# A change to a kernel

A Trainium2 kernel in raw Bass. Each change is traced through the code before it is run; then its result is given, and at the end why.

## The inputs

From the reference program:

~~~python
D_MODEL = 2048
BATCH = 1
SEQ = 256
DEPTH = 1
MIX_WIDTH = D_MODEL
ATTN_WIDTH = MIX_WIDTH // 2
LRU_WIDTH = MIX_WIDTH - ATTN_WIDTH
HEAD_DIM = 64
N_Q_HEADS = ATTN_WIDTH // HEAD_DIM
N_KV_HEADS = 4
Q_PER_KV = N_Q_HEADS // N_KV_HEADS
WINDOW = 128
BLOCK = 128
ROPE_THETA = 10000.0
LRU_BLOCK = 64
N_LRU_BLOCKS = LRU_WIDTH // LRU_BLOCK
CONV_WIDTH = 4
CONV_PAD_LEFT = 2
CONV_PAD_RIGHT = CONV_WIDTH - 1 - CONV_PAD_LEFT
LRU_C = 8.0
PEER_HEADS = 8
PEER_QDIM = 256
PEER_HALF = PEER_QDIM // 2
N_KEYS = 128
N_EXPERTS = N_KEYS * N_KEYS
PEER_TOPK = 16
PEER_CHUNK = 128
EPS = 1e-6
NEG = -1e30
Q_COLS = N_Q_HEADS * HEAD_DIM
KV_COLS = N_KV_HEADS * HEAD_DIM
IN_COLS = Q_COLS + 2 * KV_COLS + 2 * LRU_WIDTH
DEPTH_2 = 2
N_A_LAYERS = DEPTH_2 // 2
N_B_LAYERS = DEPTH_2 - N_A_LAYERS
SSD_EXPAND = 2
SSD_D_INNER = SSD_EXPAND * D_MODEL
SSD_HEAD_DIM = 64
SSD_N_HEADS = SSD_D_INNER // SSD_HEAD_DIM
SSD_N_GROUPS = 8
SSD_HEADS_PER_GROUP = SSD_N_HEADS // SSD_N_GROUPS
def setup_inputs(seed=0):
    out = dict(first_inputs(seed))
    for name, value in second_inputs(seed + 1).items():
        if name != "x":
            out[name + "_2"] = value
    return out
def setup_inputs(seed=0):
    import zlib
    import numpy as np
    out = dict(_drawn_inputs(seed))
    spreads = {}
    factors = {'sink': 8.0,
     'fwd_ba': 8.0,
     'fwd_bx': 8.0,
     'bwd_ba': 8.0,
     'bwd_bx': 8.0,
     'g_attn_out': 4.927,
     'g_lru_out': 5.356,
     'g_ffn': 8.0,
     'ada_b_2': 6.647,
     'ln_g_2': 3.938,
     'ln_b_2': 4.016,
     'a_conv_b_2': 8.0,
     'a_D_2': 8.0,
     'a_norm_g_2': 8.0}
    for name, (base, spread) in spreads.items():
        noise = np.random.default_rng([zlib.crc32(name.encode()), seed]).standard_normal(out[name].shape)
        drawn = base * np.exp(spread * noise) if base else spread * noise
        out[name] = __import__('jax').numpy.asarray(drawn.astype(out[name].dtype))
    for name, factor in factors.items():
        out[name] = (out[name] * factor).astype(out[name].dtype)
    return out
~~~

## The kernel

This version passes the check below. Parts that the changes do not touch are left out, as marked.

~~~python
from contextlib import ExitStack
import numpy as np
import concourse.bass as bass
from concourse import mybir
ALU = mybir.AluOpType
ACT = mybir.ActivationFunctionType
AX = mybir.AxisListType
F32 = mybir.dt.float32
F32R = mybir.dt.float32r
BF16 = mybir.dt.bfloat16
U32 = mybir.dt.uint32
ds = bass.ds
P = 128
S = 256
TT = S // P
D = 2048
# ... lines 17 to 26 left out
PH = 8
NK = 128
TOPK = 16
QUARTERS = 4
EB = NK // QUARTERS
# ... lines 32 to 64 left out
STREAM = [
# ... lines 66 to 70 left out
FIRST_BODY = {}
BODIES = 0
for _name, _n in STREAM:
    FIRST_BODY[_name] = BODIES
    BODIES += _n
NB = dict(STREAM)
# ... lines 77 to 88 left out
class Chain:
    def __init__(self, eng, sem):
        self.eng, self.sem, self.n = eng, sem, 0
        self.offset = None
    def __call__(self, instruction):
        self.post(instruction)
        self.wait()
    def post(self, instruction):
        instruction.then_inc(self.sem, 1)
        self.n += 1
    def wait(self, back=0):
        n = self.n - back
        self.eng.wait_ge(self.sem, n if self.offset is None else self.offset + n)
# ... lines 102 to 111 left out
def build(nc, a, out):
    ctx = ExitStack()
    with ctx:
# ... lines 115 to 119 left out
        def sem(name):
            if name not in names:
                names[name] = ctx.enter_context(nc.semaphore(name))
            return names[name]
        PS = psum("PS", [P, 8, 512])
        X = sb("X", [P, TT, D])
# ... lines 126 to 190 left out
        hid0 = sb("hid0", [P, EB, S], F32, peer)
        route = ExitStack()
        pqT = sb("pqT", [P, 2 * PH, S], F32, route)
        score = sb("score", [P, TT * 2 * PH, NK], F32, route)
        topv = sb("topv", [P, TT * 2 * PH, TOPK], F32, route)
        topi = sb("topi", [P, TT * 2 * PH, TOPK], U32, route)
        topf = sb("topf", [P, TT * 2 * PH, TOPK], F32, route)
        cand = sb("cand", [P, TT * PH, TOPK, TOPK], F32, route)
# ... lines 199 to 203 left out
        slots = sb("slots", [P, 3, TT * PH, TOPK], F32, route)
# ... lines 205 to 283 left out
        last = ExitStack()
# ... lines 285 to 295 left out
        hi_done, lo_done, tile_used = sem("hi_done"), sem("lo_done"), sem("tile_used")
        stage_hi_done, stage_lo_done = sem("stage_hi_done"), sem("stage_lo_done")
        consts_loaded, x_loaded, params_loaded = sem("consts_loaded"), sem("x_loaded"), sem("params_loaded")
        xt_turned, xt_hi_done, xt_lo_done = sem("xt_turned"), sem("xt_hi_done"), sem("xt_lo_done")
        act_free, dve_free = sem("act_free"), sem("dve_free")
        ACT_BLOCKS = {"gate": 0, "w_pq": 8, "up0": 24, "up1": 56, "up2": 88, "up3": 120, "z": 152, "k2": 184, "q2": 208}
        DVE_BLOCKS = {"rec": 0, "xbc": 8}
# ... lines 303 to 308 stand in the diff
        def one(tensor, i):
            return tensor[:, ds(i, 1), :].rearrange("p a s -> p (a s)")
        def st(first, second, s):
            return (first if s < 2 else second)[:, s % 2, :]
        def rotate(eng, link, tt, src, heads, outs):
            x = src.rearrange("p (h d) -> p h d", d=HD)
            n = heads * 32
            flat = rtmp[:, :, :].rearrange("p a s -> p (a s)")
            tmp = [flat[:, i * n:(i + 1) * n].rearrange("p (h d) -> p h d", d=32) for i in range(4)]
            cos, sin = (cw[:, CW[name] + tt * 32:CW[name] + tt * 32 + 32].unsqueeze(1).to_broadcast([P, heads, 32])
                        for name in ("cos", "sin"))
            link.post(eng.tensor_tensor(tmp[0], x[:, :, 0:32], cos, ALU.mult))
            link.post(eng.tensor_tensor(tmp[1], x[:, :, 32:64], sin, ALU.mult))
            link.post(eng.tensor_tensor(tmp[2], x[:, :, 32:64], cos, ALU.mult))
            link(eng.tensor_tensor(tmp[3], x[:, :, 0:32], sin, ALU.mult))
            for o in outs:
                link.post(eng.tensor_tensor(o[:, :, 0:32], tmp[0], tmp[1], ALU.subtract))
# ... lines 326 to 337 left out
        def _(sp):
            sp.dma_start(X[:, :, :], a["x"]).then_inc(x_loaded, 16)
            sp.dma_start(cc[:, :], a["cc"]).then_inc(consts_loaded, 16)
            sp.dma_start(pc[:, :], a["pc"]).then_inc(params_loaded, 16)
            def weight(name, j, u, half=0):
                first = name == STREAM[0][0] and type(j) is int
                if not first:
                    sp.wait_ge(lo_done, 4 * (j + FIRST_BODY[name]) + u - 3)
                sp.dma_start(raw[:, u, :], tile_source(name, j, u, half)).then_inc(raw_loaded[u], 16)
            for name, n in STREAM:
                if name[:-1] == "down":
                    for half in range(2):
                        with sp.Fori(8 * half, 8 * half + 8) as j:
# ... lines 351 to 353 left out
                if name == "xbc":
                    with sp.Fori(0, 10) as j:
# ... lines 356 to 359 left out
                    with sp.Fori(10, n) as j:
# ... lines 361 to 368 left out
                with sp.Fori(start, n) as j:
                    for u in range(4):
                        weight(name, j, u)
            for tt in range(TT):
                for half in range(2):
                    columns = slice(half * TILE, half * TILE + TILE)
                    sp.wait_ge(sem("out_ready"), 2 * tt + half + 1)
                    sp.dma_start(out[:, tt, columns], X[:, tt, columns]).then_inc(sem("stored"), 16)
            sp.wait_ge(sem("stored"), 64)
        @block.gpsimd
        def _(pool):
# ... lines 380 to 389 left out
            def low(body, u):
                pool.wait_ge(hi_done, 4 * body + u + 1)
                pool.tensor_tensor(w_lo[:, u, :], raw[:, u, :], w_hi[:, u, :].bitcast(F32), ALU.subtract)\
                    .then_inc(lo_done, 1)
            def lows(name, start=0, end=None):
                if start == 0:
                    pool.wait_ge(lo_done, 4 * (FIRST_BODY[name] + 1))
                with pool.Fori(start, end or NB[name]) as j:
                    for u in range(4):
                        low(j + (FIRST_BODY[name] + 1), u)
# ... lines 400 to 406 stand in the diff
                    .then_inc(sem(f"ada_loaded{slot}"), 16)
            def ada_tiles(stage, k, buffer):
                for q in range(3):
                    ada_tile(stage, ADA_SEGMENT[stage], k, q, q, buffer)
            for quarter in range(1, QUARTERS):
                with pool.Fori(0, 16) as k:
                    for slot, segment in enumerate((0, 5)):
                        ada_tile(f"up{quarter}", segment, k, quarter - 1, slot, ada)
                down = f"down{quarter - 1 if quarter < 3 else 3}"
                with pool.Fori(0, 16) as k:
# ... lines 417 to 421 left out
            lows("xbc", 0, 14)
# ... lines 423 to 425 left out
            lows("xbc", 14)
# ... lines 427 to 441 left out
            with pool.Fori(1, 16) as k:
# ... lines 443 to 447 left out
            with pool.Fori(0, 16) as k:
                ada_tiles("kv2", k, ada_k)
            pool.wait_ge(tile_used, 4 * FIRST_BODY["b_out"])
# ... lines 451 to 456 left out
        def _(pe):
# ... lines 458 to 461 left out
            def block_product(name, j, b, o, source=(xt_hi, xt_lo)):
                for h in range(2):
                    u = 2 * b + h
                    pe.wait_ge(lo_done, 4 * j + (4 * FIRST_BODY[name] + u + 1))
                    for k in range(8):
                        w = slice(k * P, k * P + P)
                        last = three(o, w_hi[:, u, w], w_lo[:, u, w],
                                     source[0][:, 8 * h + k, :], source[1][:, 8 * h + k, :],
                                     h == 0 and k == 0, h == 1 and k == 7)
                    last.then_inc(tile_used, 1)
            def channel_blocks(name, free, before):
                with pe.Fori(0, NB[name]) as j:
                    for b in range(2):
                        pe.wait_ge(free, 2 * j + before + b + 1)
                        block_product(name, j, b, PS[:, b, 0:S])
            def turned_blocks(name, free, before, n, between=()):
                for h in range(2):
                    pe.wait_ge(lo_done, 4 * FIRST_BODY[name] + h + 1)
                    for k in range(8):
                        pe.wait_ge(xt_lo_done, KC * n + max(8 * h + k, 8) + 1)
                        w = slice(k * P, k * P + P)
# ... lines 483 to 485 left out
                    last.then_inc(tile_used, 1)
                pe.wait_ge(free, before + 2)
                block_product(name, 0, 1, PS[:, 1, 0:S])
                start = 1
                for end, work in between:
                    if end > start:
                        with pe.Fori(start, end) as j:
                            for b in range(2):
                                pe.wait_ge(free, 2 * j + before + b + 1)
                                block_product(name, j, b, PS[:, b, 0:S])
# ... lines 496 to 507 left out
            def token_columns(tiles, body0, bank0, kpt, after=None, source=(xt_hi, xt_lo)):
                n = 16 // kpt
                for i in range(n):
                    pe.wait_ge(lo_done, tiles + (body0 * 4 + i + 1))
# ... lines 512 to 523 left out
                    last.then_inc(tile_used, 1)
# ... lines 525 to 562 left out
            def gate_block(b):
                if b < 2:
                    pe.wait_ge(sem("q_out"), 2)
                else:
                    pe.wait_ge(act_free, ACT_BLOCKS["gate"] + b + 1)
# ... lines 568 to 580 left out
            def scores(n):
# ... lines 582 to 586 left out
                for i in range(2):
                    for par in range(2):
                        h = slice(64 * par, 64 * par + 64)
# ... lines 590 to 632 left out
            def out_tile(t):
                half, m = t // 16, t % 16
                pe.wait_ge(lo_done, 4 * FIRST_BODY["w_out"] + t + 1)
# ... lines 636 to 638 left out
                for tt in range(TT):
                    for g in range(2):
                        o = PS[:, 4 * half + 2 * tt + g, :]
                        t_, c = slice(tt * P, tt * P + P), slice(g * 512, g * 512 + 512)
# ... lines 643 to 648 left out
                last.then_inc(tile_used, 1)
            pe.wait_ge(act_free, 2 + ACT_BLOCKS["gate"] + 8)
# ... lines 651 to 657 left out
                    last = pe.matmul(PS[:, 4 + c // 2, (c % 2) * S + tt * P:(c % 2) * S + tt * P + P],
                                     yn[:, tt, c * P:c * P + P], diag[:, tt, :], start=True, stop=True)
            last.then_inc(sem("y_turned"), 1)
            for t in range(4, 32):
                out_tile(t)
            pe.wait_ge(sem("x1_done"), 1)
            pe.wait_ge(sem("diag_done"), 3)
# ... lines 665 to 690 stand in the diff
            def spread_parts(n, n_before, r, bank):
                pe.wait_ge(sem("hot_done"), 2 * n + (2 * n_before + 2))
                pe.wait_ge(sem("gates_applied"), n + (n_before + 1))
                for t in range(8):
                    o = PS[:, bank + t // 4, (t % 4) * P:(t % 4) * P + 3 * EB]
                    last = pe.matmul(o, hot1[:, r, t // 2, :, t % 2], hot2_gate[:, r, :, t // 2, :, t % 2],
                                     start=True, stop=True, skip_group_check=True)
                last.then_inc(sem("gates_spread"), 1)
# ... lines 699 to 706 left out
            def up_stage(quarter, n_before):
# ... lines 708 to 710 left out
                def spread_body(j, added=0):
                    for b in range(2):
                        if b and added:
                            pe.wait_ge(sem("peer_added"), added)
                        spread_parts(2 * j + b, n_before, b, 2 + 2 * b)
                        pe.wait_ge(act_free, 2 * j + (ACT_BLOCKS[up] + b + 1))
                        block_product(up, j, b, PS[:, b, 0:S])
# ... lines 718 to 721 left out
                with pe.Fori(1, 15) as j:
                    spread_body(j)
                for b in range(2):
                    spread_parts(30 + b, n_before, b, 2 + 2 * b)
                up_body(up, 15)
            def down_tile(name, j, u, half, start=False, stop=False, last_block=None):
                pe.wait_ge(lo_done, 4 * (j + FIRST_BODY[name]) + u + 1)
                pe.wait_ge(stage_lo_done, 4 * j + (CHUNKS[name] + u + 1))
                for tt in (1, 0):
                    if tt == 0 and last_block:
                        pe.wait_ge(act_free, last_block)
                    for g in range(2):
                        o = PS[:, 4 * half + 2 * tt + g, :]
                        t, c = slice(tt * P, tt * P + P), slice(g * 512, g * 512 + 512)
# ... lines 736 to 741 left out
                last.then_inc(tile_used, 1)
            def down_stage(quarter, n_before, spreading, sums):
# ... lines 744 to 747 left out
                def body(j, half, **at_end):
                    for u in range(4):
                        if spreading and u in ((0, 1) if half == 0 else (1, 3)):
                            b = u if half == 0 else u // 2
                            spread_parts(2 * j + b, n_before, b, 4 - 4 * half + 2 * b)
                        down_tile(down, j, u, half)
                def first_body(half):
                    for u in range(4):
                        if spreading and u in ((0, 1) if half == 0 else (1, 3)):
                            b = u if half == 0 else u // 2
                            pe.wait_ge(sem("peer_added"), 2 * quarter + half)
                            spread_parts(16 * half + b, n_before, b, 4 - 4 * half + 2 * b)
                        last_block = None
                        if half == 0 and u == 0 and quarter < 3:
                            last_block = 2 + ACT_BLOCKS[f"up{quarter + 1}"] + EB
                        down_tile(down, 8 * half, u, half, start=u == 0, last_block=last_block)
                first_body(0)
                if sums:
                    if quarter:
                        pe.wait_ge(sem("peer_added"), 2 * quarter)
                    if spreading:
                        pe.wait_ge(sem("gates_applied"), 2 + n_before + 2)
# ... lines 770 to 772 left out
                with pe.Fori(1, 7) as j:
                    body(j, 0)
                for u in range(4):
                    if spreading and u < 2:
                        spread_parts(14 + u, n_before, u, 4 + 2 * u)
# ... lines 778 to 782 left out
                if spreading:
                    pe.wait_ge(sem("gates_applied"), 2 + n_before + 16)
# ... lines 785 to 853 left out
            for n in range(SHEADS):
# ... lines 855 to 858 left out
                pe.wait_ge(lo_done, 4 * FIRST_BODY["z"] + n + 1)
# ... lines 860 to 864 left out
                last.then_inc(tile_used, 1)
# ... lines 866 to 875 left out
            def norm_tile(i):
                pe.wait_ge(lo_done, 4 * FIRST_BODY["a_out"] + i + 1)
# ... lines 878 to 892 left out
                last.then_inc(tile_used, 1)
# ... lines 894 to 919 left out
            pe.wait_ge(act_free, 2 + ACT_BLOCKS["k2"] + 24)
# ... lines 921 to 945 left out
            def head_scores(h):
                pe.wait_ge(act_free, 2 + ACT_BLOCKS["q2"] + 3 * h + 3)
# ... lines 948 to 983 left out
            for i in range(24):
                h, k = i // 3, i % 3
                pe.wait_ge(act_free, ACT_BLOCKS["q2"] + i + 1)
# ... lines 987 to 995 left out
            def out_tile(i):
                part, pair = OUT_TILES[i]
                pe.wait_ge(lo_done, 4 * FIRST_BODY["b_out"] + i + 1)
# ... lines 999 to 1009 left out
                last.then_inc(tile_used, 1)
            pe.wait_ge(act_free, 2 + ACT_BLOCKS["q2"] + 24)
# ... lines 1012 to 1022 left out
        def _(act):
            def high(body, u, first=False):
                act.wait_ge(raw_loaded[u], 16 * (body + 1))
                if not first:
                    act.wait_ge(tile_used, 4 * body + u - 3)
                act.activation(w_hi[:, u, :], raw[:, u, :], ACT.Copy).then_inc(hi_done, 1)
            def bodies(name, evac=None, start=0, n=None, last=False):
                n = NB[name] if n is None else n
                with act.Fori(start, start + n) as j:
                    for u in range(4):
                        if not last:
                            high(j + FIRST_BODY[name] + 1, u)
                        if evac and u % 2 == 1:
                            act.wait_ge(tile_used, 4 * (j + FIRST_BODY[name]) + u + 1)
                            evac(2 * j + u // 2, u // 2)
# ... lines 1038 to 1058 left out
            act.sem_inc(act_free, 2)
# ... lines 1060 to 1106 left out
            act.wait_ge(tile_used, 4 * f + 12)
# ... lines 1108 to 1112 left out
            for i in range(8):
                high(f + i // 4, i % 4)
# ... lines 1115 to 1119 left out
            act.wait_ge(tile_used, 4 * f + 4)
            act.activation(kvn[:, :, :], PS[:, 0:2, :], ACT.Copy).then_inc(sem("kv_out"), 1)
            def gate_block(b):
                body = FIRST_BODY["gate"] + b // 2
                for u in (2 * (b % 2), 2 * (b % 2) + 1):
                    high(body + 1, u)
                act.wait_ge(tile_used, 4 * body + 2 * (b % 2) + 2)
                act.activation(gateT[:, b, :], PS[:, 2 + b % 2, 0:S], ACT.Copy).then_inc(act_free, 1)
# ... lines 1128 to 1136 left out
            def turned_probs(n):
# ... lines 1138 to 1140 left out
                act.activation(pT[:, :, :].rearrange("p c s -> p (c s)"), PS[:, 4:6, :].rearrange("p b n -> p (b n)"),
                               ACT.Copy).then_inc(sem("pT_done"), 1)
# ... lines 1143 to 1147 left out
            for b in range(8):
                gate_block(b)
                if b == 0:
                    act.wait_ge(sem("qk_turned"), 1)
                    act.activation(qT[:, :, :].rearrange("p c s -> p (c s)"),
                                   PS[:, 4:8, :].rearrange("p b n -> p (b n)"), ACT.Copy).then_inc(sem("qkT_done"), 1)
                    act.activation(kT[:, :, :].rearrange("p c s -> p (c s)"),
                                   PS[:, 0:2, :].rearrange("p b n -> p (b n)"), ACT.Copy).then_inc(sem("qkT_done"), 1)
# ... lines 1156 to 1159 left out
            act.wait_ge(act_free, 2 + ACT_BLOCKS["gate"] + 8)
            flat_gate = gateT[:, :, :].rearrange("p c s -> p (c s)")
            act.activation(flat_gate, flat_gate, ACT.Gelu_apprx_tanh).then_inc(sem("gate_done"), 1)
# ... lines 1163 to 1171 left out
            def recurrent_high(c):
                act.wait_ge(sem("y_lru_done"), c + 1)
                act.activation(y_hi[:, LC + c, :], convT[:, c, :], ACT.Copy).then_inc(sem("y_high"), 1)
# ... lines 1175 to 1183 left out
            def half_squares(tt, half, before=0):
                act.wait_ge(sem("x_half"), before + 2 * half + tt + 1)
                act.activation(PS[:, 2 * tt:2 * tt + 2, :].rearrange("p b n -> p (b n)"),
                               X[:, tt, half * TILE:half * TILE + TILE], ACT.Square,
                               accum_out=stat[:, 14 * half + tt:14 * half + tt + 1]).then_inc(sem("x_squared"), 1)
            for t in range(32):
                high(f + t // 4, t % 4)
                if t == 3:
                    act.wait_ge(sem("y_turned"), 1)
                    for c in range(LC):
                        act.activation(y_hi[:, c, :], PS[:, 4 + c // 2, (c % 2) * S:(c % 2) * S + S], ACT.Copy,
                                       scale=pc[:, PC["g_attn"] + c:PC["g_attn"] + c + 1]).then_inc(sem("y_high"), 1)
                if t in (20, 21):
                    half_squares(t - 20, 0)
            for tt in range(TT):
                half_squares(tt, 1)
            act.wait_ge(sem("sums_added"), 1)
            root(stat[:, 2:4], stat[:, 0:2], 1.0 / D, "eps").then_inc(sem("rms_root"), 1)
# ... lines 1202 to 1225 stand in the diff
            def up_stage(quarter):
                f = FIRST_BODY[f"up{quarter}"]
                def gelu(i, b, body):
                    act.wait_ge(tile_used, 4 * body + 2 * b + 2)
                    act.activation(one(hid[quarter % 2], i), PS[:, b, 0:S], ACT.Gelu_apprx_tanh).then_inc(act_free, 1)
                if quarter > 1:
                    act.wait_ge(stage_lo_done, CHUNKS[f"down{quarter - 2}"] + 2 * EB)
                with act.Fori(0, 15) as j:
                    for u in range(4):
                        high(j + (f + 1), u)
                        if u % 2 == 1:
                            gelu(2 * j + u // 2, u // 2, j + f)
                high(f + 16, 0)
                high(f + 16, 1)
# ... lines 1240 to 1243 left out
                high(f + 16, 2)
                high(f + 16, 3)
                gelu(31, 1, f + 15)
            def down_stage(quarter, more=False):
                f = FIRST_BODY[f"down{quarter}"]
                def body(j, first_chunk):
                    for u in range(4):
                        high(j + (f + 1), u)
                        stage_hid(quarter, first_chunk + u, u)
                with act.Fori(0, 7) as j:
# ... lines 1254 to 1259 left out
                with act.Fori(9 if quarter == 3 else 8, 15) as j:
                    body(j, 4 * j - 28)
                for u in range(4):
                    high(f + 16, u)
# ... lines 1264 to 1286 left out
            def convolved_body(j):
                for u in range(4):
                    high(j + (FIRST_BODY["xbc"] + 1), u)
# ... lines 1290 to 1292 left out
            act.activation(w_dt_hi[:, :, :], w_dt[:, :, :], ACT.Copy).then_inc(sem("w_dt_high"), 1)
# ... lines 1294 to 1298 left out
            with act.Fori(1, 8) as j:
# ... lines 1300 to 1302 left out
            act.activation(dtn[:, :, :].rearrange("p a s -> p (a s)"), PS[:, 3, 0:P], ACT.Copy)
            act.activation(acn[:, :, :].rearrange("p a s -> p (a s)"), PS[:, 3, P:2 * P], ACT.Copy)\
                .then_inc(sem("dtn_done"), 1)
            with act.Fori(8, NB["xbc"]) as j:
# ... lines 1307 to 1324 left out
            for n in range(SHEADS):
# ... lines 1326 to 1329 left out
                if n % 2:
                    b = n // 2
                    act.wait_ge(tile_used, 4 * FIRST_BODY["z"] + n + 1)
                    if b >= 2:
                        act.wait_ge(sem("y_gated"), b - 1)
                    act.activation(zt[:, b % 2, :], PS[:, z_bank[b % 2], 0:S], ACT.Tanh, scale=0.5).then_inc(act_free, 1)
                if k == 3 and g:
                    squares(g - 1, slice(0, 4), 4 * g).then_inc(sem("group_squared"), 1)
# ... lines 1338 to 1340 left out
                if n == 61:
                    act.wait_ge(sem("ssd_normed"), 2)
                    for s in range(2):
                        act.activation(st_hi[:, s, :], xbc[:, s, :], ACT.Copy).then_inc(stage_hi_done, 1)
                if n == 62:
                    squares(SG - 1, slice(0, 2), XC - 2)
            squares(SG - 1, slice(2, 4), XC).then_inc(sem("group_squared"), 1)
            f = FIRST_BODY["a_out"]
            act.wait_ge(tile_used, 4 * f)
            for i in range(4 * NB["a_out"]):
                for c in ((2, 3) if i == 0 else (i + 3,)):
                    if c < XC:
                        act.wait_ge(sem("ssd_normed"), c + 1)
                        act.activation(a_hi[:, c, :], xbc[:, c, :], ACT.Copy).then_inc(stage_hi_done, 1)
# ... lines 1355 to 1371 left out
            bodies("k2", lambda i, b: act.activation(
                one(k2T, i), PS[:, b, 0:S], ACT.Copy).then_inc(act_free, 1))
            f = FIRST_BODY["v2"]
            def values_out(g):
                act.wait_ge(tile_used, 4 * f + 8 * g + 8)
# ... lines 1377 to 1394 left out
            act.wait_ge(tile_used, 4 * f)
# ... lines 1396 to 1398 left out
            def head_query(i):
                act.wait_ge(tile_used, 4 * f + 2 * i + 2)
                if i % 3 == 0 and i:
                    act.wait_ge(sem("head_scored"), i // 3)
                act.activation(q_st[:, i % 3, :], PS[:, i % 2, 0:S], ACT.Copy, scale=float(P) ** -0.5)\
                    .then_inc(act_free, 1)
# ... lines 1405 to 1410 left out
            def head_probs(h):
# ... lines 1412 to 1416 left out
                act.activation(pT2[:, 8, :], PS[:, 4, S:S + P], ACT.Copy).then_inc(sem("pT2_done"), 1)
            def head_high(h):
                act.wait_ge(sem("o_turned"), h + 1)
                act.activation(o_hi[:, h, :], PS[:, 7, S:2 * S], ACT.Copy).then_inc(sem("o_high"), 1)
# ... lines 1421 to 1444 left out
        def _(dve):
            link = Chain(dve, dve_link)
            def low(body, u):
                dve.wait_ge(hi_done, 4 * body + u + 1)
                dve.tensor_tensor(w_lo[:, u, :], raw[:, u, :], w_hi[:, u, :].bitcast(F32), ALU.subtract)\
                    .then_inc(lo_done, 1)
            def bodies(name, evac=None):
                with dve.Fori(0, NB[name]) as j:
                    if evac:
                        link.loop(j, evac.links * 2)
                    for u in range(4):
                        low(j + FIRST_BODY[name] + 1, u)
                        if evac and u % 2 == 1:
                            dve.wait_ge(tile_used, 4 * j + (4 * FIRST_BODY[name] + u + 1))
                            evac(2 * j + u // 2, u // 2)
                if evac:
                    link.end(NB[name])
            def banks(first, n):
                return PS[:, first:first + n, :].rearrange("p b n -> p (b n)")
            def turned(n, scale, bias=None):
# ... lines 1465 to 1478 left out
                for c in range(KC):
                    if c + 1 < KC:
                        shifted(c + 1)
                    link.wait(1 if c + 1 < KC else 0)
# ... lines 1483 to 1505 left out
            def softplus_parts(o, x, e, t1, t2, t3):
                def first():
# ... lines 1508 to 1599 left out
            def maxima(n):
# ... lines 1601 to 1608 left out
                link(dve.tensor_reduce(sm[:, n, 0, :], sc[:, :, :], AX.X, ALU.max))
# ... lines 1610 to 1612 left out
            def head_rows(n):
# ... lines 1614 to 1619 left out
                dve.tensor_tensor(o, PS[:, 6, 0:S].rearrange("p (r i d) -> p r i d", r=2, i=2),
                                  sm[:, n, 1, :].rearrange("p (r i) -> p r i", r=2).unsqueeze(3)
                                  .to_broadcast([P, 2, 2, HD]), ALU.mult).then_inc(sem("attn_out"), 1)
# ... lines 1623 to 1625 left out
            for b in range(8):
                for u in (2 * (b % 2), 2 * (b % 2) + 1):
                    low(FIRST_BODY["gate"] + b // 2 + 1, u)
# ... lines 1629 to 1657 left out
            def add_columns(tt, half):
                x = X[:, tt, half * TILE:half * TILE + TILE]
                dve.tensor_tensor(x, x, banks(4 * half + 2 * tt, 2), ALU.add).then_inc(sem("x_half"), 1)
            f = FIRST_BODY["w_out"] + 1
            for t in range(32):
                low(f + t // 4, t % 4)
# ... lines 1664 to 1670 left out
                if t in (17, 18):
                    if t == 17:
                        dve.wait_ge(tile_used, 4 * FIRST_BODY["w_out"] + 16)
                    add_columns(t - 17, 0)
            dve.wait_ge(tile_used, 4 * FIRST_BODY["w_out"] + 32)
# ... lines 1676 to 1683 left out
            bodies("w_pq")
            def best(values, left, o_values, o_indices, n):
                for i in range(n):
                    link.post(dve.max(o_values(i)[:, 0:8], values(i)))
                link.wait()
                for i in range(n):
                    link.post(dve.max_index(o_indices(i)[:, 0:8], o_values(i)[:, 0:8], values(i)))
                    link.post(dve.match_replace(left(i), o_values(i)[:, 0:8], values(i), -3.0e38))
                link.wait()
                for i in range(n):
                    link.post(dve.max(o_values(i)[:, 8:16], left(i)))
                link.wait()
# ... lines 1696 to 1705 stand in the diff
                g = slice(tt * PH, (tt + 1) * PH)
                link.post(dve.tensor_tensor(cand[:, g, :, :],
                                            v[:, g, 0, :].unsqueeze(3).to_broadcast([P, PH, TOPK, TOPK]),
                                            v[:, g, 1, :].unsqueeze(2).to_broadcast([P, PH, TOPK, TOPK]), ALU.add))
            link(dve.tensor_copy(topf[:, :, :], topi[:, :, :]))
            left = score[:, :, :].rearrange("p c s -> p (c s)").rearrange("p (i n) -> p i n", n=TOPK * TOPK)
            best(lambda i: cand[:, i, :, :].rearrange("p x y -> p (x y)"), lambda i: left[:, i, :],
                 lambda i: pick[:, i, :], lambda i: seli[:, i, :], G)
            link.post(dve.tensor_scalar(selh[:, 0, :, :], seli[:, :, :], 4, None, ALU.logical_shift_right))
            link(dve.tensor_scalar(selh[:, 1, :, :], seli[:, :, :], 15, None, ALU.bitwise_and))
            link(dve.tensor_copy(self_[:, :, :, :], selh[:, :, :, :]))
            link(dve.tensor_tensor(selh[:, 0, :, :].bitcast(F32), pick[:, :, :],
                                   pick[:, :, 0:1].to_broadcast([P, G, TOPK]), ALU.subtract))
            dve.tensor_copy(pick[:, :, :], selh[:, 0, :, :].bitcast(F32)).then_inc(sem("pick_shifted"), 1)
# ... lines 1720 to 1730 stand in the diff
            dve.tensor_tensor(slots[:, 2, :, :], pick[:, :, :], rsum[:, :].unsqueeze(2).to_broadcast([P, G, TOPK]),
                              ALU.mult).then_inc(sem("slots_done"), 1)
            dve.wait_ge(sem("silu_c_done"), 1)
            dve.wait_ge(sem("slot_gate_high"), 1)
            rest = xtmp[:, 0, :]
            link(dve.tensor_tensor(rest, PS[:, 4, 0:S], slot_gate[:, 0, :], ALU.subtract))
            link(dve.tensor_copy(slot_gate[:, 1, :], rest))
            dve.tensor_tensor(slot_gate[:, 2, :], rest, slot_gate[:, 1, :], ALU.subtract)\
                .then_inc(sem("route_over"), 1)
            dve.wait_ge(sem("route_over"), 2)
# ... lines 1741 to 1748 stand in the diff
                                             slotsT[:, row, ds(8 * n, 8)].rearrange("p (a b) -> p a b", b=2)
                                             .unsqueeze(2).to_broadcast(shape), ALU.is_equal)
                match(hot2[:, r, :, :, :], base, EB, 1).then_inc(sem("keys_matched"), 1)
                match(hot1[:, r, :, :, :], 0, NK, 0).then_inc(sem("hot_done"), 1)
                dve.wait_ge(sem("keys_matched"), n + (n_before + 1))
                for part in range(3):
                    last = dve.tensor_tensor(hot2_gate[:, r, part, :, :, :], hot2[:, r, :, :, :],
                                             slot_gate[:, part, ds(8 * n, 8)].rearrange("p (a b) -> p a b", b=2)
                                             .unsqueeze(2).to_broadcast([P, 4, EB, 2]), ALU.mult)
                last\
                    .then_inc(sem("hot_done"), 1)
            def apply_parts(n, n_before, quarter, b, bank):
                dve.wait_ge(sem("gates_spread"), n + (n_before + 3))
# ... lines 1762 to 1764 left out
                dve.tensor_reduce(gate_sum[:, b, :, :], parts, AX.X, ALU.add).then_inc(sem("gates_summed"), 1)
                dve.wait_ge(sem("gates_summed"), n + (n_before + 1))
# ... lines 1767 to 1773 left out
            def mod_add(first, n, column, sums):
                dve.wait_ge(sem("ada_summed"), sums)
                return dve.tensor_tensor(mod[:, first:first + n], PS[:, 7, column:column + n],
                                         pc[:, PC["ada_b"] + first:PC["ada_b"] + first + n], ALU.add)
            def up_stage(quarter, n_before, next_spread=None):
# ... lines 1779 to 1781 left out
                def body(j):
                    for u in range(4):
                        low(j + (f + 1), u)
                        if u % 2 == 0:
                            key_rows(2 * j + (2 + u // 2), n_before, (quarter - 1) * EB, u // 2)
                            apply_parts(2 * j + u // 2, n_before, quarter - 1, u // 2, 2 + u // 2 * 2)
                        else:
                            ada_product(f"up{quarter}", j, u // 2, ada, acc_up)
                with dve.Fori(0, 3) as j:
# ... lines 1791 to 1794 left out
                with dve.Fori(3, 15) as j:
                    body(j)
                low(f + 16, 0)
                for b in range(2):
                    apply_parts(30 + b, n_before, quarter - 1, b, 2 + 2 * b)
                low(f + 16, 1)
# ... lines 1801 to 1805 left out
                if next_spread:
                    for r in range(2):
                        key_rows(r, *next_spread, r)
                low(f + 16, 2)
                low(f + 16, 3)
# ... lines 1811 to 1814 left out
            def add_half(quarter, half):
                dve.wait_ge(tile_used, 4 * (FIRST_BODY[f"down{quarter}"] + 8 * half + 8))
# ... lines 1817 to 1824 left out
                for tt in (1, 0):
                    x = X[:, tt, half * TILE:half * TILE + TILE]
                    last = dve.tensor_tensor(x, x, banks(4 * half + 2 * tt, 2), ALU.add)
                last.then_inc(sem("peer_added"), 1)
            def down_stage(quarter, n_before=0, spreading=False, sums=False, products=True, next_spread=None, more=False):
# ... lines 1830 to 1832 left out
                def body(j, first_chunk, half):
                    for u in range(4):
                        low(j + (f + 1), u)
                        stage_hid(quarter, first_chunk + u, 4 * j + (4 + u), u)
                        if spreading and u in ((0, 1) if half == 0 else (1, 3)):
                            b = u if half == 0 else u // 2
                            key_rows(2 * j + (2 + b), n_before, 3 * EB, b)
                            apply_parts(2 * j + b, n_before, 3, b, 4 - 4 * half + 2 * b)
                        if products and u:
                            ada_product(f"down{quarter}", j, u - 1, ada, acc_down)
                first = 1 if spreading else 3
                with dve.Fori(0, first) as j:
                    body(j, 4 * j + 4, 0)
                if sums:
                    link.post(mod_add(4 * quarter, 4, 0, 2 * quarter + 1))
# ... lines 1848 to 1851 left out
                with dve.Fori(first, 7) as j:
# ... lines 1853 to 1855 left out
                with dve.Fori(8, 15) as j:
                    body(j, 4 * j - 28, 1)
                if spreading:
                    low(f + 16, 0)
                    for b in range(2):
                        apply_parts(30 + b, n_before, 3, b, 2 * b)
                    dve.wait_ge(sem("gates_applied"), 2 + n_before + EB)
                for u in range(4):
                    if not (spreading and u == 0):
                        low(f + 16, u)
                    if more:
                        stage_hid(quarter + 1, u, u, u)
                    if products and u:
                        ada_product(f"down{quarter}", 15, u - 1, ada, acc_down)
                    if next_spread and u in (1, 2):
# ... lines 1871 to 1879 stand in the diff
            down_stage(1, sums=True, next_spread=(2 * EB, 2 * EB))
            up_stage(3, 2 * EB, next_spread=(3 * EB, 3 * EB))
            dve.wait_ge(act_free, 2 + ACT_BLOCKS["up3"] + EB)
            down_stage(2, 3 * EB, spreading=True, sums=True, products=False, more=True)
            down_stage(3)
            dve.wait_ge(sem("x_squared"), 10)
            dve.tensor_tensor(stat[:, 0:2], stat[:, 0:2], stat[:, 14:16], ALU.add).then_inc(sem("sums_added"), 1)
# ... lines 1887 to 1894 left out
            for half in range(2):
                k = slice(half * 8, half * 8 + 8)
                dve.tensor_tensor(w_dt_lo[:, k, :], w_dt[:, k, :], w_dt_hi[:, k, :].bitcast(F32), ALU.subtract)\
                    .then_inc(sem("w_dt_split"), 1)
            def convolved_body(j):
                for b in range(2):
                    i = 2 * j + b
                    dve.wait_ge(tile_used, 4 * j + (4 * FIRST_BODY["xbc"] + 2 * b + 2))
# ... lines 1903 to 1906 left out
            def rows_scaled(tt):
                dve.wait_ge(sem("rows_loaded"), 16)
                dve.scalar_tensor_tensor(X[:, tt, :], X[:, tt, :], rstd3[:, tt:tt + 1],
                                         row[:, :], ALU.mult, ALU.mult).then_inc(sem("x3_done"), 1)
            hp = slice(0, SHEADS)
# ... lines 1912 to 1918 left out
            first, second = softplus_parts(dts[:, 0, :], dtt[:, 1, :], dtt[:, 0, :], dtt[:, 2, :], dtt[:, 3, :], dtt[:, 4, :])
            first()
# ... lines 1921 to 1931 left out
            with dve.Fori(6, 22) as j:
# ... lines 1933 to 1935 left out
            def scaled_group(g):
# ... lines 1937 to 1939 left out
                for tt in range(TT):
                    dve.tensor_tensor(xd[:, g % 2, tt, :].rearrange("p (h d) -> p h d", d=64),
                                      PS[:, (0 if g else 5) + tt, :].rearrange("p (h d) -> p h d", d=64),
                                      dtn[:, tt, 8 * g:8 * g + 8].unsqueeze(2).to_broadcast([P, 8, 64]), ALU.mult)\
# ... lines 1944 to 1952 left out
            with dve.Fori(22, NB["xbc"]) as j:
# ... lines 1954 to 1965 left out
            def add(c):
# ... lines 1967 to 1969 left out
                dve.wait_ge(act_free, c + (2 + ACT_BLOCKS["z"] + 1))
# ... lines 1971 to 2002 left out
            dve.wait_ge(lo_done, 4 * (FIRST_BODY["z"] + 1))
# ... lines 2004 to 2035 left out
            A_PARTS = ((0, 1024, 0, 2), (1024, 512, 4, 1), (1536, 512, 6, 1))
            def part_product(part, tt):
                first, n, bank, step = A_PARTS[part]
                dve.wait_ge(sem("gate_loaded"), 16)
                dve.wait_ge(tile_used, 4 * f + (32, 48, 64)[part])
                link(dve.tensor_tensor(a_product[:, tt, 0:n], banks(bank + step * tt, step), a_gate[:, first:first + n], ALU.mult))
            def part_added(part, tt):
                first, n, bank, step = A_PARTS[part]
                x = X[:, tt, first:first + n]
                link(dve.scalar_tensor_tensor(x, x, ALPHA, a_product[:, tt, 0:n], ALU.mult, ALU.add))
            def part_moments(part, tt):
                first, n, bank, step = A_PARTS[part]
# ... lines 2048 to 2077 left out
            link.wait()
# ... lines 2079 to 2126 left out
            def shifted_low(c):
                dve.wait_ge(xt_hi_done, 4 * KC + c + 1)
                link.wait()
# ... lines 2130 to 2196 left out
            def add_part(part):
                c = slice(part * 512, part * 512 + 512)
                dve.wait_ge(tile_used, 4 * f + (7, 8, 12, 16)[part])
# ... lines 2200 to 2203 left out
                for tt in range(TT):
                    link.wait(1)
                    link.post(dve.scalar_tensor_tensor(X[:, tt, c], X[:, tt, c], ALPHA, last_product[:, tt, :],
                                                       ALU.mult, ALU.add))
                for tt in range(TT):
                    link.wait(1)
# ... lines 2210 to 2220 left out
            link.wait()
# ... lines 2222 to 2245 left out
            link.wait()
# ... lines 2247 to 2361 left out
~~~

## The check

Each version is built for the chip and then run in the instruction-level simulator with its race detector on. The run must end, and the outputs must be finite and agree with the reference within bounds. A version can fail by a data race, a semaphore race, a deadlock, NaN or inf, wrong values, a read of memory that it has not written, or a refusal by the build. The simulator fills memory that was never written with NaN and refuses most reads of bytes that still belong to an earlier tile.

## Change 1, to the kernel above

~~~diff
--- before.py
+++ after.py
@@ -303,6 +303,7 @@
         CHUNKS = {"down0": 0, "down1": 64, "down2": 128, "down3": 192, "a_out": 256}
         z_bank = (7, 4)
         PIECE_AT = {0: 0, 1: 1, 4: 2, 8: 3}
+        POOL_BODIES = 12
         GATE_UNITS = [(kind, pair) for kind in (0, 2, 1, 3) for pair in range(LC // 2)]
         dve_link = sem("dve_link")
         block = ctx.enter_context(nc.Block())
@@ -400,7 +401,7 @@
             def load_row(n):
                 pool.dma_start(decay_rows[:, n % 4, :], decay_kept[n].partition_broadcast(P))\
                     .then_inc(sem(f"decay_loaded{n % 4}"), 16)
-            lows("up0")
+            lows("up0", 0, POOL_BODIES)
             def ada_tile(stage, segment, k, q, slot, buffer):
                 pool.wait_ge(sem(f"ada_used{slot}"), k + (ADA_LOADS[stage, slot] + 1))
                 pool.dma_start(buffer[:, slot, :], a["ada_w"][3 * k + (48 * segment + q)])\
@@ -665,26 +666,33 @@
             turn(1, lambda tt: diag[:, tt, :])
             turned_blocks("w_pq", act_free, ACT_BLOCKS["w_pq"], 1)
             pe.wait_ge(sem("keys_loaded"), 16)
-            pe.wait_ge(act_free, 2 + ACT_BLOCKS["w_pq"] + 16)
-            for tt in range(TT):
+            def score_keys(tt):
+                if tt == 0:
+                    pe.wait_ge(act_free, 2 + ACT_BLOCKS["w_pq"] + 16)
+                else:
+                    pe.wait_ge(sem("scores_out"), 1)
                 for i in range(2 * PH):
-                    last = pe.matmul(PS[:, 4 * tt + i // 4, (i % 4) * NK:(i % 4 + 1) * NK],
+                    last = pe.matmul(PS[:, 4 - 2 * tt + i // 4, (i % 4) * NK:(i % 4 + 1) * NK],
                                      pqT[:, i, tt * P:tt * P + P], skT[:, i, :], start=True, stop=True)
-            last.then_inc(sem("keys_scored"), 1)
-            pe.wait_ge(sem("scores_out"), 2)
+                last.then_inc(sem("keys_scored"), 1)
             def up_body(name, j):
                 for b in range(2):
                     pe.wait_ge(act_free, 2 * j + (ACT_BLOCKS[name] + b + 1))
                     block_product(name, j, b, PS[:, b, 0:S])
-            with pe.Fori(0, 13) as j:
+            for b in range(2):
+                pe.wait_ge(act_free, ACT_BLOCKS["up0"] + b + 1)
+                block_product("up0", 0, b, PS[:, b, 0:S])
+                score_keys(b)
+            with pe.Fori(1, 12) as j:
                 up_body("up0", j)
             pe.wait_ge(sem("slots_done"), 1)
+            pe.wait_ge(sem("scores_out"), 2)
             for what in range(3):
                 for tt in range(TT):
                     last = pe.transpose(PS[:, 2 + what, tt * P:tt * P + P],
                                         slots[:, what, tt * PH:(tt + 1) * PH, :].rearrange("p h k -> p (h k)"), ident)
             last.then_inc(sem("slots_turned"), 1)
-            with pe.Fori(13, 16) as j:
+            with pe.Fori(12, 16) as j:
                 up_body("up0", j)
             pe.wait_ge(sem("route_over"), 2)
             pe.sem_inc(sem("gates_spread"), 2)
@@ -1202,24 +1210,28 @@
             turned(1, lambda c: pc[:, PC["g_ffn"] + c:PC["g_ffn"] + c + 1])
             bodies("w_pq", lambda i, b: act.activation(
                 one(pqT, i), PS[:, b, 0:S], ACT.Copy).then_inc(act_free, 1))
-            act.wait_ge(sem("keys_scored"), 1)
-            for tt in range(TT):
-                last = act.activation(score[:, tt * 16:(tt + 1) * 16, :].rearrange("p c s -> p (c s)"),
-                                      PS[:, 4 * tt:4 * tt + 4, :].rearrange("p b n -> p (b n)"), ACT.Copy)
-                last.then_inc(sem("scores_out"), 1)
             act.activation(silu_c[:, :], pc[:, PC["cond"]:PC["cond"] + KC], ACT.Silu).then_inc(sem("silu_c_done"), 1)
             first_gelu = lambda i, b: act.activation(
                 one(hid0, i), PS[:, b, 0:S], ACT.Gelu_apprx_tanh).then_inc(act_free, 1)
-            bodies("up0", first_gelu, 0, 9)
+            for tt in range(TT):
+                for u in (2 * tt, 2 * tt + 1):
+                    high(FIRST_BODY["up0"] + 1, u)
+                act.wait_ge(tile_used, 4 * FIRST_BODY["up0"] + 2 * tt + 2)
+                act.activation(hid0[:, tt, :], PS[:, tt, 0:S], ACT.Gelu_apprx_tanh).then_inc(act_free, 1)
+                act.wait_ge(sem("keys_scored"), tt + 1)
+                act.activation(score[:, tt * 16:(tt + 1) * 16, :].rearrange("p c s -> p (c s)"),
+                               PS[:, 4 - 2 * tt:8 - 2 * tt, :].rearrange("p b n -> p (b n)"), ACT.Copy)\
+                    .then_inc(sem("scores_out"), 1)
+            bodies("up0", first_gelu, 1, 8)
             act.wait_ge(sem("pick_shifted"), 1)
             act.activation(pick[:, :, :], pick[:, :, :], ACT.Exp).then_inc(sem("pick_exp"), 1)
-            bodies("up0", first_gelu, 9, 4)
+            bodies("up0", first_gelu, 9, 3)
             act.wait_ge(sem("slots_turned"), 1)
             act.activation(slot_gate[:, 0, :], PS[:, 4, 0:S], ACT.Copy).then_inc(sem("slot_gate_high"), 1)
             act.activation(iota2[:, :, :], cc[:, CC["iota"]:CC["iota"] + NK].unsqueeze(2).to_broadcast([P, NK, 2]),
                            ACT.Copy)
             act.activation(slotsT[:, :, :], PS[:, 2:4, 0:S], ACT.Copy).then_inc(sem("route_over"), 1)
-            bodies("up0", first_gelu, 13, 3)
+            bodies("up0", first_gelu, 12, 4)
             def stage_hid(quarter, chunk, u):
                 act.activation(st(st_hi, st2_hi, u), one(hid[quarter % 2], chunk), ACT.Copy)\
                     .then_inc(stage_hi_done, 1)
@@ -1696,10 +1708,15 @@
                 for i in range(n):
                     link.post(dve.max_index(o_indices(i)[:, 8:16], o_values(i)[:, 8:16], left(i)))
                 link.wait()
-            dve.wait_ge(sem("scores_out"), 2)
-            workk = pqT[:, :, :].rearrange("p c s -> p (c s)").rearrange("p (i n) -> p i n", n=NK)
-            best(lambda i: score[:, i, :], lambda i: workk[:, i, :], lambda i: topv[:, i, :], lambda i: topi[:, i, :],
-                 TT * 2 * PH)
+            def best_keys(tt):
+                k = 2 * PH * tt
+                dve.wait_ge(sem("scores_out"), tt + 1)
+                rest = cand[:, PH:2 * PH, :, :].rearrange("p g x y -> p (g x y)") if tt == 0 \
+                    else pqT[:, 0:PH, :].rearrange("p c s -> p (c s)")
+                best(lambda i: score[:, k + i, :], lambda i: rest[:, i * NK:i * NK + NK], lambda i: topv[:, k + i, :],
+                     lambda i: topi[:, k + i, :], 2 * PH)
+            for tt in range(TT):
+                best_keys(tt)
             v = topv[:, :, :].rearrange("p (g h) k -> p g h k", h=2)
             G = TT * PH
             for tt in range(TT):
@@ -1720,11 +1737,26 @@
             f = topf[:, :, :].rearrange("p (g h) k -> p g h k", h=2)
             match = pqT[:, :, :].rearrange("p c s -> p (c s)").rearrange("p (i x y) -> p i x y", x=TOPK, y=TOPK)
             sixteen = cc[:, CC["iota16"]:CC["iota16"] + TOPK]
+            QG = G // 4
+            quarter_shape = [P, QG, TOPK, TOPK]
             for h in range(2):
-                link(dve.tensor_tensor(match, sixteen.unsqueeze(1).unsqueeze(1).to_broadcast([P, G, TOPK, TOPK]),
-                                       self_[:, h, :, :].unsqueeze(3).to_broadcast([P, G, TOPK, TOPK]), ALU.is_equal))
-                link(dve.tensor_tensor(match, match, f[:, :, h, :].unsqueeze(2).to_broadcast([P, G, TOPK, TOPK]), ALU.mult))
-                link(dve.tensor_reduce(slots[:, h, :, :], match, AX.X, ALU.add))
+                for q in range(4):
+                    g = slice(q * QG, q * QG + QG)
+                    if h:
+                        link.wait(3)
+                    link.post(dve.tensor_tensor(match[:, g, :, :],
+                                                sixteen.unsqueeze(1).unsqueeze(1).to_broadcast(quarter_shape),
+                                                self_[:, h, g, :].unsqueeze(3).to_broadcast(quarter_shape), ALU.is_equal))
+                for q in range(4):
+                    g = slice(q * QG, q * QG + QG)
+                    link.wait(3)
+                    link.post(dve.tensor_tensor(match[:, g, :, :], match[:, g, :, :],
+                                                f[:, g, h, :].unsqueeze(2).to_broadcast(quarter_shape), ALU.mult))
+                for q in range(4):
+                    g = slice(q * QG, q * QG + QG)
+                    link.wait(3)
+                    link.post(dve.tensor_reduce(slots[:, h, g, :], match[:, g, :, :], AX.X, ALU.add))
+            link.wait()
             dve.wait_ge(sem("pick_exp"), 1)
             link(dve.tensor_reduce(rsum[:, :], pick[:, :, :], AX.X, ALU.add))
             link(dve.reciprocal(rsum[:, :], rsum[:, :]))
@@ -1741,8 +1773,9 @@
             for slot in range(3):
                 dve.sem_inc(sem(f"ada_used{slot}"), 1)
             dve.sem_inc(sem("gates_applied"), 2)
-            def key_rows(n, n_before, base, r):
-                dve.wait_ge(sem("gates_spread"), n + (n_before + 1))
+            def key_rows(n, n_before, base, r, first=False):
+                if not first:
+                    dve.wait_ge(sem("gates_spread"), n + (n_before + 1))
                 def match(o, first, w, row):
                     shape = [P, 4, w, 2]
                     return dve.tensor_tensor(o, iota2[:, first:first + w, :].unsqueeze(1).to_broadcast(shape),
@@ -1871,9 +1904,12 @@
                         key_rows(u - 1, *next_spread, u - 1)
                 add_half(quarter, 1)
             for r in range(2):
-                key_rows(r, 0, 0, r)
+                key_rows(r, 0, 0, r, first=True)
+            dve.wait_ge(lo_done, 4 * (FIRST_BODY["up0"] + POOL_BODIES + 1))
+            with dve.Fori(POOL_BODIES, NB["up0"]) as j:
+                for u in range(4):
+                    low(j + (FIRST_BODY["up0"] + 1), u)
             dve.wait_ge(act_free, 2 + ACT_BLOCKS["up0"] + EB)
-            dve.wait_ge(lo_done, 4 * (FIRST_BODY["up1"] + 1))
             up_stage(1, 0)
             down_stage(0, sums=True, next_spread=(EB, EB))
             up_stage(2, EB)
~~~

### Trace

Step 1. Hunks in order.
- `POOL_BODIES = 12` is a new constant.
- Pool: `lows("up0", 0, POOL_BODIES)` does 12 bodies where it did 16.
- PE: key scores become `score_keys(tt)`, interleaved with up0 body 0. Banks change to 4-7 for tt=0 and 2-5 for tt=1, `keys_scored` gets two increments, and the slot transposes (banks 2, 3, 4) move from before body 13 to before body 12.
- ACT: up0 body 0 is written out with the two score copies; the loops become 1..8, 9..11 and 12..15; the Silu moves up.
- DVE: `best_keys(tt)` uses scratch from `cand` or `pqT`.
- DVE: the match/mult/reduce is cut into four quarters with `link.wait(3)`.
- DVE: `key_rows(..., first=True)` drops a `gates_spread` wait.
- DVE: lows of up0 trips 12..15 are added, and the wait on `FIRST_BODY["up1"]` is removed.

Step 2. Pool's share. Write F for `FIRST_BODY["up0"]`. Pool runs j = 0..11 and calls `low(j + (F+1), u)`, so it makes bodies F+1..F+12. It starts after `lo_done` 4*(F+1), when DVE's `bodies("w_pq")` has finished body F. DVE later waits for `4 * (F + POOL_BODIES + 1)` = 4F+52, which is every low through F+12, then runs j = 12..15 and makes F+13..F+16. F+16 is up1's body 0, as before. Could a `lo_done` count be met by two engines' increments mixed? DVE's first increment follows all of Pool's, so the count stays one sequence. DVE's next lows, in `up_stage(1)`, follow on the same FIFO engine, so the removed up1 wait loses nothing.

Step 3. PE and ACT over up0 body 0. Before up0, `act_free` is 2+8+16 = 26, and ACT_BLOCKS["up0"] is 24.
- PE b=0 waits 25, writes bank 0 and brings `tile_used` to 4F+2. `score_keys(0)` waits 26, so all sixteen `pqT` rows are copied. It fills banks 4-7 with i//4 = 0..3 and raises `keys_scored` to 1.
- PE b=1 waits 26 and writes bank 1. `score_keys(1)` waits `scores_out` 1.
- ACT tt=0: `high(F+1, 0)` waits `tile_used` 4F+1 and u=1 waits 4F+2. The Gelu of bank 0 makes `act_free` 27. It then waits `keys_scored` 1, copies `PS[:, 4:8, :]`, and `scores_out` is 1.
- ACT tt=1: u=2 waits 4F+3 and u=3 waits 4F+4, both from PE's b=1, which needs nothing further from ACT. Then the Gelu, `keys_scored` 2 and the copy of `PS[:, 2:6, :]`.
- PE j=1, b=0 waits 2+24+1 = 27, already given.

No cycle appears in this handshake.

Step 4. Do the banks collide? Banks 4 and 5 are rewritten for tt=1 only after `scores_out` 1, the completion of ACT's read. Banks 2 and 3 were written by the old scores under the same `act_free` 26. While ACT reads 4-7, PE writes bank 1; while ACT reads 2-5, PE writes banks 0 and 1. The slot transposes into 2, 3 and 4 follow `pe.wait_ge(sem("scores_out"), 2)`. Each score matmul is a single start/stop group, and the Trainium skill's PSUM page says a first matmul clears bits over its bank, not data, so neighbouring 128-column pieces survive. The banks are ordered.

Step 5. Does the middle of up0 deadlock? ACT runs j = 1..8, then waits `pick_shifted`. DVE reaches that after `scores_out` 2 with no need of later up0 work. ACT then does the Exp and j = 9..11. PE runs j = 1..11, needing lows through F+11, all Pool's. It waits `slots_done`, which DVE gives after `pick_exp`. The transposes raise `slots_turned`; ACT has ended j=11, whose last high is F+12 at `tile_used` 4F+48, reached by PE's j=11. ACT then gives `slot_gate_high` and one `route_over`; DVE gives the other.

PE j=12 needs `act_free` 49 and 50; 2+24+24 = 50 is there, and Pool makes F+12. PE j=13 needs F+13 from DVE, which needs `route_over` 2, two `key_rows` and `lo_done` 4F+52. None of these needs PE past j=12, and ACT's high F+13 comes in j=12. The last trip gives 2+24+32 = 58, DVE's `act_free` wait. It runs out.

Step 6. Scratch for `best_keys`. For tt=0 it is `cand[:, 8:16]`, 8*256 = 2048 floats, exactly 16 rows of 128. For tt=1 it is `pqT[:, 0:8]`, also 2048. PE still reads `pqT` during the tt=0 pass, so does DVE write it too early? The tt=1 pass opens with `scores_out` 2, ACT's copy after `keys_scored` 2, hence after PE's last read. `cand` is overwritten by the sums only after `best`'s final `link.wait()`. ACT's late write goes to `score[:, 16:32]` while DVE reads rows 0..15. The indices stay 0..127 per row, so `topi` means the same as before.

Step 7. The `link.wait(3)` pipeline. With base N, h=0 posts equality N+1..N+4. Mult q=0 has n = N+4 and waits N+1, which is equality q=0; q=3 has n = N+7 and waits N+4. Reduce q=0 has n = N+8 and waits N+5, mult q=0. For h=1, equality q=0 has n = N+12 and waits N+9, the reduce that read that quarter; its mult waits N+13 with n = N+16. The closing `link.wait()` covers the last reduces before `slots_done`. VectorE is strict FIFO per the Trainium skill's tensor-engine page, so each count names its instruction.

Shapes: `f[:, g, h, :]` and `self_[:, h, g, :]` are [P,4,16] broadcast to [P,4,16,16]; `match[:, g]` covers 4*256 floats of the 4096. All agree.

Step 8. `key_rows(first=True)`. The dropped waits were `gates_spread` 1 and 2, met by PE's `sem_inc` after all of up0. What did they guard? No spread has yet read `hot1` or `hot2_gate`, so there is no such reader to wait for. Their inputs, `iota2`, `slotsT` and `slot_gate`, are covered by `dve.wait_ge(sem("route_over"), 2)`. If the hot buffers reuse route space, its readers are finished: PE's `slots` reads through `slots_turned`, its `pqT` reads through `keys_scored`. Their allocation is left out, so an overlap with an up0 operand cannot be excluded from print. PE's `sem_inc(gates_spread, 2)` remains, so `apply_parts` at n=0 still waits 3. `hot_done` and `keys_matched` totals are unchanged.

Step 9. Pool reaches the ada loads earlier, after 12 bodies. Each waits `ada_used`, whose first increment is DVE's, after `route_over` 2, so route memory is released. The earlier Silu writes only `silu_c` from `pc`, after ACT's last w_pq copy; its reader waits `silu_c_done`. `hid0[:, tt, :]` equals `one(hid0, i)` for i = 0, 1.

Step 10. Every handshake counted closes, and no fault was found. The riskiest new access is DVE's early write of the hot buffers while PE is still in up0; the `route_over` 2 wait closes it for route memory, with the unseen allocation as the residue. Next is the `pqT` scratch, closed by `scores_out` 2. The forecast is a pass.

Verdict before the run: it passes the check (chance of passing: 86 in 100).

### Result

The version passed the check. It also gave the right result on a Trainium2 chip.

## Why change 1 passed

A near version failed with a data race:

~~~text
RaceCondition: Single-core race (core 0)
WRITE(pqT) without proper synchronization with prior op READ(pqT) which is PE instruction #2625, but this WRITE is only synchronized with PE instructions through #2576.
Prior Instruction I-4179 :  PE Matmult wait:S[scores_out]>=1 out=[dt.float32@PS_set+1024:[[4096, 128], [1, 128]]] in=[dt.float32@cand_set:[[4096, 128], [1, 128]], dt.float32@pqT_set+128:[[4096, 128], [1, 128]]] start_tensor_calc=True stop_tensor_calc=True tile_size=(128, 128) tile_position=(0, 0) 
[cut]
~~~

From that version to this one:

~~~diff
--- before.py
+++ after.py
@@ -1712,7 +1712,8 @@
                 k = 2 * PH * tt
                 dve.wait_ge(sem("scores_out"), tt + 1)
-                best(lambda i: score[:, k + i, :], lambda i: workk[:, k + i, :], lambda i: topv[:, k + i, :],
+                rest = cand[:, PH:2 * PH, :, :].rearrange("p g x y -> p (g x y)") if tt == 0 \
+                    else pqT[:, 0:PH, :].rearrange("p c s -> p (c s)")
+                best(lambda i: score[:, k + i, :], lambda i: rest[:, i * NK:i * NK + NK], lambda i: topv[:, k + i, :],
                      lambda i: topi[:, k + i, :], 2 * PH)
-            workk = pqT[:, :, :].rearrange("p c s -> p (c s)").rearrange("p (i n) -> p i n", n=NK)
             for tt in range(TT):
                 best_keys(tt)
@@ -1742,4 +1743,6 @@
                 for q in range(4):
                     g = slice(q * QG, q * QG + QG)
+                    if h:
+                        link.wait(3)
                     link.post(dve.tensor_tensor(match[:, g, :, :],
                                                 sixteen.unsqueeze(1).unsqueeze(1).to_broadcast(quarter_shape),
~~~

The new overlap is DVE's first top-k pass running while PE still scores the second token tile. `best_keys(0)` starts at `scores_out` 1. That value follows `keys_scored` 1, so it covers only `score_keys(0)`. `score_keys(1)` starts on the same increment and reads `pqT[:, i, tt * P:tt * P + P]` for all 16 rows.

The near version gave that pass `workk[:, k + i, :]`, which for tt=0 is the first 2048 floats, `pqT[:, 0:8]`. Its message names this pair: a WRITE of pqT against a PE matmul that waits `scores_out` >= 1, writes `PS_set+1024` (bank 2) and reads `pqT_set+128` (row 0, tt=1).

Here tt=0 uses `cand[:, PH:2 * PH, :, :]`. The tt=1 pass takes `pqT[:, 0:PH, :]` only after `scores_out` 2, which follows `keys_scored` 2 and so PE's last read. The half matters too: the message shows the same matmul reading `cand_set` from offset 0, so `skT` likely occupies the first 2048 floats of `cand`, and `PH:2 * PH` starts just past them.

The old kernel used all of `workk` after `dve.wait_ge(sem("scores_out"), 2)`. The rule comes from code and message: in this part of the kernel, PE and DVE are ordered only through semaphores.

The trace in hindsight. Step 6 decided it: it asked whether DVE writes `pqT` while PE still reads it, and closed that with `scores_out` 2, the exact hazard of the near run. Recounted: `act_free` 26, 50 and 58, `lo_done` 4F+52, and the waits N+1, N+5, N+9 and N+13 all hold.

Step 6 did not ask where `skT` lies; its allocation is left out, and the message points to the lower half of `cand`. Step 10 ranked the hot buffers above this scratch. Step 8's doubt about their unseen allocation is settled for the checker by the pass; on the chip there is one right result, which does not prove order there. `link.wait(3)` under `if h` removed alone is not run.

To carry over. When a stage is split so that its first half starts after a smaller semaphore count, check each scratch buffer of that half against what the other engine still reads for the second half, including operands that may share its memory.
